# A change to a kernel

A Trainium2 kernel in raw Bass. Each change is traced through the code before it is run; then its result is given, and at the end why.

## The inputs

From the reference program:

~~~python
D_MODEL = 2048
BATCH = 1
SEQ = 256
DEPTH = 1
D_RNN = 2048
N_RNN_BLOCKS = 8
RNN_BLOCK = D_RNN // N_RNN_BLOCKS
CONV_WIDTH = 4
LRU_C = 8.0
N_Q_HEADS = 32
N_KV_HEADS = 4
HEAD_DIM = 64
Q_GROUP = N_Q_HEADS // N_KV_HEADS
WINDOW = 128
ATTN_BLOCK = 128
ROPE_THETA = 10000.0
D_FF = 4 * D_MODEL
RMS_EPS = 1e-6
NEG_INF = -1e30
IN_SPLITS = (D_RNN, D_RNN, N_Q_HEADS * HEAD_DIM, N_KV_HEADS * HEAD_DIM, N_KV_HEADS * HEAD_DIM, D_MODEL, D_MODEL)
IN_OFFSETS = tuple(int(o) for o in np.cumsum(IN_SPLITS)[:-1])
D_IN = int(sum(IN_SPLITS))
ATT_HEADS = 8
ATT_QK_DIM = 64
ATT_V_DIM = 2 * ATT_QK_DIM
D_ATT = ATT_HEADS * ATT_V_DIM
D_ATT_QK = ATT_HEADS * 2 * ATT_QK_DIM
Q_BLOCK = 128
D_SSM = D_MODEL // 2
SSM_GROUP = 16
SSM_GROUPS = D_SSM // SSM_GROUP
SSM_STATE = 64
DT_MIN = 1e-3
DT_MAX = 1e-1
IN_SIZES = (D_ATT_QK, D_ATT_QK, D_ATT, D_ATT, D_SSM, D_SSM, D_MODEL, D_MODEL)
N_IN = sum(IN_SIZES)
_drawn_inputs = setup_inputs
def setup_inputs(seed=0):
    out = dict(first_inputs(seed))
    for name, value in second_inputs(seed + 1).items():
        if name != "x":
            out[name + "_2"] = value
    return out
def setup_inputs(seed=0):
    import zlib
    import numpy as np
    out = dict(_drawn_inputs(seed))
    spreads = {}
    factors = {'b_rg_a': 8.0,
     'b_rg_x': 8.0,
     'attn_sinks': 3.726,
     'ln_gain_2': 8.0,
     'q_norm_gain_2': 8.0,
     'k_norm_gain_2': 8.0,
     'lambda_q1_2': 8.0,
     'lambda_k1_2': 8.0,
     'lambda_q2_2': 64.0,
     'lambda_k2_2': 64.0,
     'subln_gain_2': 64.0,
     'ssm_lambda_re_2': 64.0,
     'ssm_lambda_im_2': 64.0,
     'ssm_log_dt_2': 64.0,
     'ssm_b_re_2': 64.0,
     'ssm_b_im_2': 64.0,
     'ssm_c_re_2': 64.0,
     'ssm_c_im_2': 64.0,
     'ssm_d_2': 7.525,
     'w_glu_2': 3.001,
     'b_glu_2': 64.0}
    for name, (base, spread) in spreads.items():
        noise = np.random.default_rng([zlib.crc32(name.encode()), seed]).standard_normal(out[name].shape)
        drawn = base * np.exp(spread * noise) if base else spread * noise
        out[name] = __import__('jax').numpy.asarray(drawn.astype(out[name].dtype))
    for name, factor in factors.items():
        out[name] = (out[name] * factor).astype(out[name].dtype)
    return out
~~~

## The kernel

This version passes the check below. Parts that the changes do not touch are left out, as marked.

~~~python
from contextlib import ExitStack, contextmanager
import numpy as np
import concourse.bass as bass
from concourse import mybir
P = 128
F32 = mybir.dt.float32
F32R = mybir.dt.float32r
I32 = mybir.dt.int32
ALU = mybir.AluOpType
ACT = mybir.ActivationFunctionType
AX = mybir.AxisListType
ds = bass.ds
SEQ, D, DFF = 256, 2048, 8192
TT = SEQ // P
KT = D // P
NC = 512
QPC = NC // P
RING = 4
LEAD = RING - 1
NH = D // NC
# ... lines 21 to 32 left out
        self.eng, self.sem, self.base, self.n, self.at, self.per = eng, sem, 0, 0, None, 0
    def mark(self, ins):
        ins.then_inc(self.sem, 1)
        self.n += 1
        return ins
# ... lines 38 to 47 left out
        self.at, self.per, self.n = i, per, 0
# ... lines 49 to 51 left out
        self.at, self.n = None, 0
FIRST_ROWS = [("norm_mix_pre", 16), ("conv_w", 64), ("conv_b", 16), ("b_rg_a", 16), ("b_rg_x", 16)]
SECOND_ROWS = [("lru_lambda", 16), ("norm_mlp_pre", 16), ("ln_gain_2", 16), ("ssm_d_2", 8), ("b_glu_2", 8),
               ("ssm_lambda_re_2", 32), ("ssm_lambda_im_2", 32)]
def columns(rows):
    at, out = 0, {}
# ... lines 58 to 62 left out
COL1, COL2 = columns(FIRST_ROWS), columns(SECOND_ROWS)
def griffin_block_then_ssm_block(nc, a, inv_freq, out):
    with ExitStack() as ctx:
        def sb(name, shape, dt=F32):
# ... lines 67 to 73 left out
        def sem(name):
            return ctx.enter_context(nc.semaphore(name))
# ... lines 76 to 78 left out
        h_hi = sb("h_hi", [P, KT, SEQ], F32R)
        h_lo = sb("h_lo", [P, KT, SEQ], F32R)
        slab_dg, slab_dgr = two_views("slab_dg", [P, 2 * KT, SEQ])
        slab_d, slab_g = slab_dg[:, 0:KT, :], slab_dg[:, KT:2 * KT, :]
# ... lines 83 to 87 left out
        stg = sb("stg", [P, TT, NC])
        tmp = sb("tmp", [P, TT, NC])
        tmp2 = sb("tmp2", [P, TT, NC])
        pt1 = sb("pt1", [P, P])
        pt2 = sb("pt2", [P, P])
        ident = sb("ident", [P, P])
        cosb = sb("cosb", [P, TT, 32])
        sinb = sb("sinb", [P, TT, 32])
# ... lines 96 to 99 left out
        v_tok = sb("v_tok", [P, TT, SEQ])
        sinks = sb("sinks", [P, 32])
        mask = sb("mask", [P, 3 * P])
        ssq = sb("ssq", [P, TT, NH])
# ... lines 104 to 121 left out
        acc = [ps(f"acc{n}", [P, 2 * NC]) for n in range(2)]
        tps = ps("tps", [P, 2 * NC])
        side = [ps(f"side{n}", [P, NC]) for n in range(2)]
        raw_landed = [sem(f"raw_landed{s}") for s in range(RING)]
        acc_free = [sem(f"acc_free{n}") for n in range(2)]
# ... lines 127 to 135 stand in the diff
        e_lam_ready, lam_ready = sem("e_lam_ready"), sem("lam_ready")
        a_chain, v_chain, g_chain = sem("a_chain"), sem("v_chain"), sem("g_chain")
        sq_ready, ms_ready, rstd_ready = sem("sq_ready"), sem("ms_ready"), sem("rstd_ready")
        x_new, row_ready, row_copied = sem("x_new"), sem("row_ready"), sem("row_copied")
        sc_ready, sc_read, neg_ready = sem("sc_ready"), sem("sc_read"), sem("neg_ready")
        exp_ready, pt_done, pt_copied = sem("exp_ready"), sem("pt_done"), sem("pt_copied")
        pv_done, att_out = sem("pv_done"), sem("att_out")
# ... lines 143 to 149 stand in the diff
        b_copied, c_ready, c_turned = sem("b_copied"), sem("c_ready"), sem("c_turned")
        c_copied = sem("c_copied")
# ... lines 152 to 162 left out
        w_in, w_up, w_down = a["w_in"][0], a["w_mlp_up"][0], a["w_mlp_down"][0]
# ... lines 164 to 166 left out
        o_k = 3 * D
# ... lines 168 to 172 left out
        S = KT // 2
        K8 = 8
        PAIR = S + K8 // 2
        U_KV, U_QX = 0, 1
        U_YR = U_QX + 2 * NH
# ... lines 178 to 180 left out
        U_END = U_MLP + 8 * NH
        U_U = U_END
        U_ZS = U_U + 2
        U_Q = U_ZS + 2
        U_GLU = U_Q + 8
# ... lines 186 to 188 left out
        G_U, G_ZS, G_Q, G_GLU = U_U * S, U_ZS * S, U_Q * S, U_GLU * S
# ... lines 190 to 192 left out
        T_K, T_QX = NH, NH + 1
        T_MIX = T_QX + 2 * NH
        T_MLP_IN = T_MIX + NH
        T_MLP = T_MLP_IN + NH
        T_N2 = T_MLP + 4 * NH
        T_A = T_N2 + NH
        T_B = T_A + 2 * NH
        H_X, H_ATT, H_MIX, H_MLP_IN, H_MLP = 0, NH, 2 * NH, 3 * NH, 4 * NH
# ... lines 201 to 229 left out
        def span(i, stride, const, n=1):
            return slice(const, const + n) if i is None else ds(i * stride + const, n)
        block = ctx.enter_context(nc.Block())
        @block.sync
# ... lines 234 to 252 stand in the diff
                src = weights[k0 * P:(k0 + 2) * P, col]
                sp.dma_start(raw[:, s % RING, :, :], src.rearrange("(t p) n -> p t n", p=P)).then_inc(raw_landed[s % RING], 16)
            def unit(weights, col, g0, k_tiles=KT, k0=0):
                for s in range(k_tiles // 2):
# ... lines 257 to 263 stand in the diff
            with sp.Fori(1, 3) as i:
                for j in range(2):
                    unit(w_in, ds(past(i, 2 * NC, o_yr + j * NC), NC), past(i, 2 * S, (U_YR + j) * S))
            with sp.Fori(1, NH + 1) as i:
# ... lines 268 to 303 left out
        def _(pool):
# ... lines 305 to 332 left out
            for n in range(5):
                pool.wait_ge(ms_ready, n + 1)
                pool.tensor_tensor(small[:, 6:8], small[:, 4:6], neg_half[:, 0:2], ALU.pow).then_inc(rstd_ready, 1)
# ... lines 336 to 342 stand in the diff
                            for b in range(2):
# ... lines 344 to 349 left out
                    pool.dma_start(slab_f[:, 0:8, :].rearrange("p k c -> p (k c)"),
                                   a["norm_mix_post"].broadcast_to([P, D])).then_inc(post_landed, 16)
                    pool.dma_start(slab_f[:, 8:16, :].rearrange("p k c -> p (k c)"),
                                   a["norm_mlp_post"].broadcast_to([P, D])).then_inc(post_landed, 16)
# ... lines 354 to 394 left out
        x_tok = slab_i[:, :, :].rearrange("p (t k) c -> p t (k c)", t=TT)
        e_tok = slab_e[:, :, :].rearrange("p (t k) c -> p t (k c)", t=TT)
# ... lines 397 to 404 left out
        rstd, half_rstd = small[:, 6:8], small[:, 10:12]
        row = t_low
        def tok(bank):
            return bank[:, :].rearrange("p (t n) -> p t n", t=TT)
        def feat(bank):
            return bank[:, :].rearrange("p (k c) -> p k c", c=SEQ)
        def x_bank(c, b):
            if c % 2 == 0:
                return tps[:, b * SEQ:(b + 1) * SEQ]
            return side[b // 2][:, b % 2 * SEQ:(b % 2 + 1) * SEQ]
# ... lines 415 to 424 left out
        def _(act):
            chain = Chain(act, a_chain)
            def settle():
                act.wait_ge(ident_ready, 1)
            def split_hi(i, stride, const, j):
                act.wait_ge(raw_landed[j % RING], lin(i, stride // RING * 16, 16 * ((const + j) // RING + 1)))
                if i is not None or const + j >= RING:
                    act.wait_ge(pe_used, lin(i, stride, const + j - LEAD))
                nc.scalar.activation(w_hi[:, j % RING], raw[:, j % RING], ACT.Copy).then_inc(hi_ready, 1)
            def steps(i, stride, const, hooks=None, subgroups=S, start=0):
                for j in range(start, subgroups):
                    split_hi(i, stride, const, j + LEAD)
                    for f in (hooks or {}).get(j, []):
                        f()
            def unit_over(i, stride, const):
                act.wait_ge(pe_used, lin(i, stride, const + S))
            def evac_hi(dest, t_index, scale=1.0):
                act.wait_ge(tps_ready, t_index)
                settle()
                if isinstance(scale, float):
                    nc.scalar.activation(dest, feat(tps), ACT.Copy, scale=scale).then_inc(tps_hi, 1)
                    return
                for b in range(QPC):
# ... lines 448 to 475 stand in the diff
                nc.scalar.activation(pi2[:, 1, :], pi2[:, 0, :], ACT.Sin, scale=0.5).then_inc(sin_ready, 1)
            def exponentials():
                act.wait_ge(lam_exp, 1)
# ... lines 479 to 491 stand in the diff
                    settle()
                    nc.scalar.activation(k_c[:, :].unsqueeze(1), k_t[:, span(i, 1, c), :], ACT.Copy)
                    nc.scalar.activation(q_c, feat(tps), ACT.Copy).then_inc(tps_free, 1)
                def exps(h):
# ... lines 496 to 499 left out
                    nc.scalar.activation(prob[h % 2][:, 0:P], prob[h % 2][:, 0:P], ACT.Exp, bias=att[:, h, 2:3],
                                         accum_out=att[:, h, 4:5])
                    nc.scalar.activation(prob[h % 2][:, P:], prob[h % 2][:, P:], ACT.Exp, bias=att[:, h, 3:4],
                                         accum_out=att[:, h, 5:6]).then_inc(exp_ready, 1)
                def pt_copy(h):
# ... lines 505 to 507 left out
                    nc.scalar.activation(prob_t[h % 2], tps[:, 0:3 * P], ACT.Copy).then_inc(pt_copied, 1)
# ... lines 509 to 512 left out
                    places.append(((at + TURN_AFTER[units] + 1) // 2, lambda h=h: pt_copy(h)))
# ... lines 514 to 538 stand in the diff
                nc.scalar.activation(slab_er[:, c * QPC:(c + 1) * QPC, :], a4, ACT.Copy).then_inc(y_hi_ready, 1)
            for c in range(NH):
                u = U_YR + c
                def gates():
# ... lines 543 to 548 left out
                    for m in range(QPC):
                        ins = nc.scalar.activation(i4[:, m, :], side[m // 2][:, m % 2 * SEQ:(m % 2 + 1) * SEQ], ACT.Tanh,
                                                   scale=0.5, bias=half_b[:, KT + c * QPC + m:KT + c * QPC + m + 1])
# ... lines 552 to 566 left out
                if c:
# ... lines 568 to 576 stand in the diff
                steps(i, 4 * S, u * S, hooks)
                if n % 2 == 0:
                    unit_over(i, 4 * S, u * S)
                    if n == 2:
# ... lines 581 to 587 stand in the diff
            with act.Fori(0, NH - 1) as i:
# ... lines 589 to 593 left out
            for c in range(NH):
                u = U_OUT + c
                steps(None, 0, u * S, {3: [lambda: mix_high(None, NH - 1)]} if c == 0 else None)
                unit_over(None, 0, u * S)
                for t in range(TT):
# ... lines 599 to 617 stand in the diff
            act.wait_ge(rstd_ready, 3)
            with act.Fori(0, NH) as f:
                for n in range(8):
# ... lines 621 to 623 left out
                    if n < 4:
                        unit_over(f, 8 * S, (U_MLP + n) * S)
                        act.wait_ge(stg_ready, f * 4 + (T_MLP + n))
                        for t in range(TT):
                            ins = nc.scalar.activation(tmp[:, t, :], tok(acc[(U_MLP + n) % 2])[:, t, :], ACT.Relu,
                                                       scale=rstd[:, t:t + 1])
# ... lines 630 to 632 left out
            for t in range(TT):
                ins = nc.scalar.activation(slab_h[:, 8 * t:8 * t + 8, :].rearrange("p k c -> p (k c)"), e_tok[:, t, :], ACT.Square,
                                           accum_out=ssq[:, t, 0:1])
            ins.then_inc(sq_ready, 1)
# ... lines 637 to 641 left out
            ln_gain = pt2[:, COL2["ln_gain_2"]:COL2["ln_gain_2"] + KT]
            for c in range(NH):
                if c >= 2:
                    steps(None, 0, G_U, None, c - 1, start=c - 2)
# ... lines 646 to 653 stand in the diff
                act.wait_ge(z_ready, c + 1)
                nc.scalar.activation(tmp[:, :, :], stg[:, :, :], ACT.Tanh, scale=0.5).then_inc(tanh_ready, 1)
            def ks(i, c):
                settle()
                for j in range(4):
                    ins = nc.scalar.activation(k_round[:, j, :], t_row, ACT.Identity,
                                               scale=s5p[:, 7, span(i, 8, 4 * c + j)], bias=c_round)
# ... lines 661 to 681 left out
            def c_copy(i, c):
                act.wait_ge(c_turned, lin(i, 2, c + 1))
                nc.scalar.activation(c_t[:, 0, :], tps[:, 2 * P:3 * P], ACT.Copy)
                nc.scalar.activation(c_t[:, 1:3, :], tps[:, 2 * P:4 * P].rearrange("p (n c) -> p n c", n=2), ACT.Copy,
                                     scale=-1.0).then_inc(c_copied, 1)
# ... lines 687 to 798 left out
        def _(dve):
            chain = Chain(dve, v_chain)
            V = nc.vector
            def split_lo(i, stride, const, j):
                dve.wait_ge(hi_ready, lin(i, stride, const + j + 1))
                V.tensor_tensor(w_lo[:, j % RING], raw[:, j % RING], w_hi[:, j % RING].bitcast(F32), ALU.subtract)\
                    .then_inc(lo_ready, 1)
            def steps(i, stride, const, hooks=None, subgroups=S, start=0):
                for j in range(start, subgroups):
                    split_lo(i, stride, const, j + LEAD)
                    for f in (hooks or {}).get(j, []):
                        f()
            def unit_over(i, stride, const):
                dve.wait_ge(pe_used, lin(i, stride, const + S))
            def evac_lo(hi, lo, hi_index, scale=1.0):
                dve.wait_ge(tps_hi, hi_index)
                if isinstance(scale, float):
                    V.scalar_tensor_tensor(lo, feat(tps), scale, hi.bitcast(F32), ALU.mult, ALU.subtract)\
                        .then_inc(tps_free, 1)
                    return
                for b in range(QPC):
                    ins = V.scalar_tensor_tensor(lo[:, b, :], tps[:, b * SEQ:(b + 1) * SEQ], scale[:, b:b + 1],
                                                 hi[:, b, :].bitcast(F32), ALU.mult, ALU.subtract)
                ins.then_inc(tps_free, 1)
            def mean_square(columns, sq_index):
                dve.wait_ge(sq_ready, sq_index)
                if columns > 1:
                    chain.link(V.tensor_reduce(small[:, 8:10], ssq[:, :, 0:columns], AX.X, ALU.add))
                    src = small[:, 8:10]
                else:
                    src = ssq[:, :, 0]
                V.tensor_scalar(small[:, 4:6], src, 1.0 / D, EPS, ALU.mult, ALU.add).then_inc(ms_ready, 1)
            def reduce_angle(x, k, r):
                chain.link(V.tensor_scalar(k, x, 1.0 / TWO_PI, ROUND, ALU.mult, ALU.add))
                chain.link(V.tensor_scalar(k, k, ROUND, None, ALU.subtract))
                chain.link(V.scalar_tensor_tensor(r, k, -PI_A, x, ALU.mult, ALU.add))
# ... lines 835 to 850 stand in the diff
                chain.link(V.tensor_scalar(lru[:, 2, :], lam, -1.0, None, ALU.mult))
                chain.link(V.tensor_tensor(lru[:, 0, :], lam, lru[:, 2, :], ALU.max))
                dve.wait_ge(side_landed, 64)
# ... lines 854 to 860 left out
                chain.mark(V.tensor_scalar(half_b[:, :], pt1[:, COL1["b_rg_a"]:COL1["b_rg_a"] + 32], 0.5, None, ALU.mult))
                reduce_angle(pi2[:, 2, :], pi2[:, 3, :], pi2[:, 0, :]).then_inc(ang_ready, 1)
            def cosines_and_lambda():
                dve.wait_ge(sin_ready, 1)
# ... lines 865 to 870 stand in the diff
                log_dt = s5p[:, 10:12, :].rearrange("p a t -> p (a t)").rearrange("p (t h) -> p t h", h=2)
# ... lines 872 to 885 left out
            def softplus():
# ... lines 887 to 901 left out
            def rotate(bank, heads, t, dest, twice):
# ... lines 903 to 909 left out
                for d in dest:
                    chain.mark(V.tensor_tensor(d[:, :, 0, :], xc[:, :, 0, :], xs[:, :, 1, :], ALU.subtract))
                    ins = V.tensor_tensor(d[:, :, 1, :], xc[:, :, 1, :], xs[:, :, 0, :], ALU.add)
# ... lines 913 to 920 stand in the diff
                ins = rotate(tok(acc[0]), 4, t, [both[:, :, e] for e in range(2)], t == TT - 1)
            ins.then_inc(stg_ready, 1)
            dve.wait_ge(stg_ready, T_K + 1)
            dve.sem_inc(acc_free[0], 1)
            def rotate_q(i, c):
                unit_over(i, 2 * S, (U_QX + 2 * c) * S)
                if i is None:
                    dve.wait_ge(tps_ready, T_K + 1)
# ... lines 929 to 934 left out
            def attention(i, c, units):
# ... lines 936 to 946 left out
                def finish(h):
# ... lines 948 to 951 left out
                    if h == 0:
                        dve.wait_ge(tps_ready, lin(i, 2, 2 * c + T_QX + 1))
# ... lines 954 to 957 left out
                    ins.then_inc(att_out if h < 7 else stg_ready, 1)
                places = []
                for h in range(8):
                    at = SCORES_AT[units][h]
# ... lines 962 to 967 stand in the diff
            steps(None, 0, U_QX * S)
            rotate_q(None, 0)
            with dve.Fori(0, NH - 1) as i:
# ... lines 971 to 981 stand in the diff
            def conv(c, taps):
                dve.wait_ge(acc_free[0], c + 2)
                chain.wait()
                for k in taps:
# ... lines 986 to 998 left out
                        chain.wait()
# ... lines 1000 to 1006 stand in the diff
                at = slice(c * QPC, (c + 1) * QPC)
                dve.wait_ge(y_hi_ready, c + 1)
                chain.mark(V.tensor_tensor(slab_ir[:, at, :], a4, slab_er[:, at, :].bitcast(F32), ALU.subtract))
            for c in range(NH):
# ... lines 1011 to 1031 left out
                             5: conv_b, 6: [states]}
                else:
# ... lines 1034 to 1039 stand in the diff
                u = U_MIX + 4 * c + n
                steps(i, 4 * S, u * S, hooks)
                if n % 2:
                    unit_over(i, 4 * S, u * S)
                    dve.wait_ge(acc_free[(u - 1) % 2], lin(i, 2, (u - 1) // 2 + 1))
                    V.scalar_tensor_tensor((tmp2 if n == 1 else tmp)[:, :, :], tmp[:, :, :], 1.0, tok(acc[u % 2]),
                                           ALU.add, ALU.mult).then_inc(acc_free[u % 2], 1)
                if n == 3:
                    dve.wait_ge(acc_free[u % 2], lin(i, 2, u // 2 + 1))
                    dve.wait_ge(tps_ready, lin(i, 1, T_MIX + c))
# ... lines 1050 to 1062 left out
            for c in range(NH):
# ... lines 1064 to 1066 left out
                dve.wait_ge(sq_ready, c + 2)
                dve.wait_ge(post_landed, 48)
                V.tensor_tensor(e_tok[:, :, at], tok(acc[u % 2]), post[:, 0:1, at].broadcast_to([P, TT, NC]), ALU.mult)\
                    .then_inc(acc_free[u % 2], 1)
            def residual(c, scaled):
                at = slice(c * NC, (c + 1) * NC)
                for t in range(TT):
# ... lines 1074 to 1086 stand in the diff
            dve.wait_ge(rstd_ready, 2)
            mlp_gain = pt2[:, COL2["norm_mlp_pre"]:COL2["norm_mlp_pre"] + KT]
            for c in range(NH):
                residual(c, e_tok)
# ... lines 1091 to 1094 left out
            dve.sem_inc(stg_ready, NH)
            dve.wait_ge(x_new, 4)
# ... lines 1097 to 1160 left out
            def b_bar():
# ... lines 1162 to 1173 left out
                V.memset(v_tok[:, 0, :], 0.0).then_inc(t_ready, 1)
            for c in range(NH):
                if c >= 2:
                    steps(None, 0, G_U, None, c - 1, start=c - 2)
                x_low(c, H_N2, ln_gain)
            mean_square(NH, 8)
            steps(None, 0, G_U, {4: [s5_angles]}, start=2)
# ... lines 1181 to 1187 stand in the diff
                V.tensor_tensor(u_feat[:, c * QPC:(c + 1) * QPC, :], feat(acc[(U_U + c) % 2]), rows, ALU.mult)\
                    .then_inc(acc_free[(U_U + c) % 2], 1)
            def z_out(c):
# ... lines 1191 to 1193 left out
                V.tensor_tensor(xc4, feat(acc[(U_ZS + c) % 2]), rows, ALU.mult).then_inc(z_ready, 1)
                dve.wait_ge(z_ready, c + 1)
                dve.sem_inc(acc_free[(U_ZS + c) % 2], 1)
# ... lines 1197 to 1380 left out
        def _(pe):
            T = nc.tensor
            def unit(i, g_stride, g0, u_stride, u, hi, lo, by_feature=False, hooks=None, before=None, k_tiles=KT):
                par = u % 2
                hooks, before = hooks or {}, before or {}
                if i is not None or u >= 2:
                    pe.wait_ge(acc_free[par], lin(i, u_stride // 2, u // 2))
                for s in range(k_tiles // 2):
                    for f in before.get(s, []):
                        f()
                    pe.wait_ge(lo_ready, lin(i, g_stride, g0 + s + 1))
                    for e in range(2):
                        k = 2 * s + e
                        first, last = k == 0, k == k_tiles - 1
                        wh, wl = w_hi[:, s % RING, e, :], w_lo[:, s % RING, e, :]
                        if by_feature:
                            for m in range(QPC):
                                o = acc[par][:, m * SEQ:(m + 1) * SEQ]
                                c = slice(m * P, (m + 1) * P)
                                T.matmul(o, wh[:, c], hi[:, k, :], start=first and m % 2 == 0, stop=False,
                                         skip_group_check=True)
                                T.matmul(o, wh[:, c], lo[:, k, :], start=False, stop=False, skip_group_check=True)
                                ins = T.matmul(o, wl[:, c], hi[:, k, :], start=False, stop=last, skip_group_check=True)
                        else:
                            for t in range(TT):
                                o = acc[par][:, t * NC:(t + 1) * NC]
                                c = slice(t * P, (t + 1) * P)
                                T.matmul(o, hi[:, k, c], wh, start=first, stop=False)
                                T.matmul(o, hi[:, k, c], wl, start=False, stop=False)
                                ins = T.matmul(o, lo[:, k, c], wh, start=False, stop=last)
                        if e == 1:
                            ins.then_inc(pe_used, 1)
                        for f in hooks.get(k, []):
                            f()
            def turn(i, stride, t_index, blocks=QPC):
                pe.wait_ge(stg_ready, lin(i, stride, t_index + 1))
                if i is not None or t_index:
                    pe.wait_ge(tps_free, lin(i, stride, t_index))
                for t in range(TT):
                    for b in range(blocks):
# ... lines 1421 to 1435 stand in the diff
                                          x_tok[:, t, c * NC + b * P:c * NC + (b + 1) * P], ident[:, :])
                ins.then_inc(tps_ready, 1)
            pe.wait_ge(ident_ready, 1)
            pe.wait_ge(rows_landed, 16 * (len(FIRST_ROWS) + len(SECOND_ROWS)))
# ... lines 1440 to 1447 stand in the diff
                        pe.wait_ge(tps_free, lin(i, 2, 2 * c + T_QX + 1))
# ... lines 1449 to 1462 left out
                def by_v(h):
# ... lines 1464 to 1471 left out
                    T.matmul(tps[:, at + 64:at + P], pt[:, 2 * P:3 * P], v[1], start=False, stop=True).then_inc(pv_done, 1)
                places = [(2, lambda: turn(i, 2, T_QX + 2 * c))]
                for h in range(8):
                    at = SCORES_AT[units][h]
                    places.append((at, lambda h=h: scores(h)))
# ... lines 1477 to 1483 stand in the diff
                beside_xr, beside_q = attention(i, 0, 2)
                beside_q.setdefault(KT - 2, []).append(lambda: turn(i, 2, T_QX + 1))
                unit(i, 2 * S, (U_QX + 1) * S, 2, U_QX + 1, h_hi, h_lo, by_feature=True, hooks=beside_xr)
# ... lines 1487 to 1515 left out
            for c in range(NH):
                unit(None, 0, (U_OUT + c) * S, 0, U_OUT + c, slab_dr, slab_gr,
                     hooks={5: [lambda: turn(None, 0, T_MIX + NH - 1)]} if c == 0 else None,
                     before={6: [lambda: pe.wait_ge(tps_free, T_MIX + NH)]} if c == 0 else None)
            for c in range(NH):
                turn_x(c, T_MLP_IN, 0)
            pe.wait_ge(tps_free, T_MLP_IN + NH)
            with pe.Fori(0, NH) as f:
                for n in range(8):
                    hooks = {5: [lambda c=n - 1: turn(f, 4, T_MLP + c)]} if 1 <= n <= 4 else None
                    before = {6: [lambda: pe.wait_ge(tps_free, f * 4 + (T_MLP + 4))]} if n == 4 else None
                    hi, lo = (h_hi, h_lo) if n < 4 else (slab_dr, slab_gr)
# ... lines 1528 to 1545 stand in the diff
            def turn_b(i, c):
# ... lines 1547 to 1658 left out
~~~

## The check

Each version is built for the chip and then run in the instruction-level simulator with its race detector on. The run must end, and the outputs must be finite and agree with the reference within bounds. A version can fail by a data race, a semaphore race, a deadlock, NaN or inf, wrong values, a read of memory that it has not written, or a refusal by the build. The simulator fills memory that was never written with NaN and refuses most reads of bytes that still belong to an earlier tile.

## Change 1, to the kernel above

~~~diff
--- before.py
+++ after.py
@@ -127,9 +127,10 @@
         hi_ready, lo_ready, pe_used = sem("hi_ready"), sem("lo_ready"), sem("pe_used")
         stg_ready, tps_ready, tps_hi = sem("stg_ready"), sem("tps_ready"), sem("tps_hi")
         tps_free = sem("tps_free")
-        x_landed, rows_landed, side_landed = sem("x_landed"), sem("rows_landed"), sem("side_landed")
+        rows_landed, side_landed = sem("rows_landed"), sem("side_landed")
         post_landed, lam_landed, b_landed = sem("post_landed"), sem("lam_landed"), sem("b_landed")
         out_landed = sem("out_landed")
+        x_landed = [sem(f"x_landed{c}") for c in range(NH)]
         ident_ready, pt_ready, cols_ready = sem("ident_ready"), sem("pt_ready"), sem("cols_ready")
         mask_ready, mask2_ready, v_ready = sem("mask_ready"), sem("mask2_ready"), sem("v_ready")
         ang_ready, sin_ready, lam_exp = sem("ang_ready"), sem("sin_ready"), sem("lam_exp")
@@ -143,7 +144,7 @@
         rgw_landed = [sem(f"rgw_landed{n}") for n in range(2)]
         conv_ready, rg_done, w_ready = sem("conv_ready"), sem("rg_done"), sem("w_ready")
         d_ready, root_ready, y_ready = sem("d_ready"), sem("root_ready"), sem("y_ready")
-        y_hi_ready = sem("y_hi_ready")
+        y_hi_ready, gelu_ready = sem("y_hi_ready"), sem("gelu_ready")
         z_ready, tanh_ready, zs_ready = sem("z_ready"), sem("tanh_ready"), sem("zs_ready")
         s5_ang, s5_trig, t_ready = sem("s5_ang"), sem("s5_trig"), sem("t_ready")
         u_tile_ready, b_ready, b_turned = sem("u_tile_ready"), sem("b_ready"), sem("b_turned")
@@ -234,19 +235,6 @@
         def _(sp):
             x_in = a["x"][0].rearrange("(t p) d -> p t d", p=P)
             x_view = slab_i[:, :, :].rearrange("p (t k) c -> p t (k c)", t=TT)
-            sp.dma_start(x_view, x_in).then_inc(x_landed, 16)
-            for rows, tile in ((FIRST_ROWS, 0), (SECOND_ROWS, 1)):
-                at = 0
-                for name, n in rows:
-                    src = a[name]
-                    if name == "conv_w":
-                        src = src[0].rearrange("w (r c) -> (w r) c", c=P)
-                    elif len(src.shape) == 3:
-                        src = src[0].rearrange("(r g) s -> r (g s)", g=2)
-                    else:
-                        src = src[0].rearrange("(r c) -> r c", c=P)
-                    sp.dma_start(stg[at:at + n, tile, 0:P], src).then_inc(rows_landed, 16)
-                    at += n
             def load(weights, col, k0, g, s):
                 if not isinstance(g, int) or g >= RING:
                     sp.wait_ge(lo_ready, g - LEAD)
@@ -257,7 +245,13 @@
                     load(weights, col, k0 + 2 * s, g0 + s, s)
             def past(i, stride, const):
                 return i * stride + (const - stride)
-            unit(w_in, slice(o_k, o_k + NC), U_KV * S)
+            for c in range(NH):
+                at = slice(c * NC, (c + 1) * NC)
+                sp.dma_start(x_view[:, :, at], x_in[:, :, at]).then_inc(x_landed[c], 16)
+                if c < LEAD:
+                    load(w_in, slice(o_k, o_k + NC), 2 * c, U_KV * S + c, c)
+            for s in range(LEAD, S):
+                load(w_in, slice(o_k, o_k + NC), 2 * s, U_KV * S + s, s)
             with sp.Fori(1, NH + 1) as i:
                 unit(w_in, ds(past(i, NC, o_q), NC), past(i, 2 * S, U_QX * S))
                 unit(w_in, ds(past(i, NC, o_xr), NC), past(i, 2 * S, (U_QX + 1) * S))
@@ -336,7 +330,7 @@
                 if n == 0:
                     for c in range(NH):
                         if c == 1:
-                            pool.wait_ge(stg_ready, NH)
+                            pool.wait_ge(tps_ready, NH)
                         if c >= 2:
                             pool.wait_ge(rg_done, c - 1)
                         for g, name in enumerate(("w_rg_a", "w_rg_x")):
@@ -448,28 +442,37 @@
                     ins = nc.scalar.activation(dest[:, b, :], tps[:, b * SEQ:(b + 1) * SEQ], ACT.Copy,
                                                scale=scale[:, b:b + 1])
                 ins.then_inc(tps_hi, 1)
-            act.wait_ge(x_landed, 16)
-            for t in range(TT):
-                ins = nc.scalar.activation(slab_d[:, 8 * t:8 * t + 8, :].rearrange("p k c -> p (k c)"), x_tok[:, t, :], ACT.Square,
-                                           accum_out=ssq[:, t, 0:1])
-            ins.then_inc(sq_ready, 1)
+            for rows, tile in ((FIRST_ROWS, 0), (SECOND_ROWS, 1)):
+                at = 0
+                for name, n in rows:
+                    src = a[name]
+                    if name == "conv_w":
+                        src = src[0].rearrange("w (r c) -> (w r) c", c=P)
+                    elif len(src.shape) == 3:
+                        src = src[0].rearrange("(r g) s -> r (g s)", g=2)
+                    else:
+                        src = src[0].rearrange("(r c) -> r c", c=P)
+                    act.dma_start(stg[at:at + n, tile, 0:P], src).then_inc(rows_landed, 16)
+                    at += n
             act.wait_ge(pt_ready, 1)
             nc.scalar.activation(pt1[:, :], tps[:, 0:P], ACT.Copy)
             nc.scalar.activation(pt2[:, :], tps[:, P:2 * P], ACT.Copy).then_inc(cols_ready, 1)
-            def h_chunk(c, t0, col):
-                if c:
-                    act.wait_ge(tps_ready, t0 + c)
+            def x_high(c, t0, col):
+                act.wait_ge(tps_ready, t0 + c + 1)
+                for b in range(QPC):
+                    at = c * QPC + b
+                    ins = nc.scalar.activation(h_hi[:, at, :], x_bank(c, b), ACT.Copy, scale=col[:, at:at + 1])
+                ins.then_inc(tps_hi, 1)
+            def x_squares(c, first_x):
+                if first_x is None:
+                    act.wait_ge(x_landed[c], 16)
+                else:
+                    act.wait_ge(x_new, first_x + c + 1)
                 for t in range(TT):
-                    ins = nc.scalar.activation(stg[:, t, :], x_tok[:, t, c * NC:(c + 1) * NC], ACT.Copy,
-                                               scale=rstd[:, t:t + 1])
-                ins.then_inc(stg_ready, 1)
-                evac_hi(h_hi[:, c * QPC:(c + 1) * QPC, :], t0 + c + 1, col[:, c * QPC:(c + 1) * QPC])
-            def first_unit(t0, const, col, hooks=None):
-                for c in range(NH):
-                    if c >= 2:
-                        steps(None, 0, const, hooks, c - 1, start=c - 2)
-                    h_chunk(c, t0, col)
-                steps(None, 0, const, hooks, start=2)
+                    ins = nc.scalar.activation(e_tok[:, t, c * NC:(c + 1) * NC], x_tok[:, t, c * NC:(c + 1) * NC],
+                                               ACT.Square, accum_out=ssq[:, t, c:c + 1])
+                if c == NH - 1:
+                    ins.then_inc(sq_ready, 1)
             def rotary_sines():
                 act.wait_ge(ang_ready, 1)
                 nc.scalar.activation(sinb[:, :, :], pi2[:, 0, :], ACT.Sin)
@@ -479,13 +482,26 @@
                 nc.scalar.activation(lam4[:, 2:4], lam4[:, 0:2], ACT.Exp)
                 nc.scalar.activation(s5p[:, 2, :], s5p[:, 9, :], ACT.Exp).then_inc(lam_exp, 1)
                 nc.scalar.activation(lru[:, 1, :], lru[:, 0, :], ACT.Exp, scale=-1.0).then_inc(e_lam_ready, 1)
-            for j in range(LEAD):
-                split_hi(None, 0, 0, j)
+            def row_copy(index):
+                act.wait_ge(row_ready, index)
+                nc.scalar.activation(row[:, :], side[0][:, 0:SEQ], ACT.Copy).then_inc(row_copied, 1)
+            mix_gain = pt1[:, COL1["norm_mix_pre"]:COL1["norm_mix_pre"] + KT]
+            x_high(0, 0, mix_gain)
+            split_hi(None, 0, 0, 0)
+            split_hi(None, 0, 0, 1)
+            x_high(1, 0, mix_gain)
+            split_hi(None, 0, 0, 2)
+            hooks = {0: [lambda: x_squares(0, None), lambda: x_squares(1, None)], 1: [lambda: x_squares(2, None), lambda: x_squares(3, None)],
+                     4: [rotary_sines], 5: [exponentials]}
+            for c in range(2, NH):
+                x_high(c, 0, mix_gain)
+                steps(None, 0, U_KV * S, hooks, c - 1, start=c - 2)
+            steps(None, 0, U_KV * S, hooks, start=2)
+            unit_over(None, 0, U_KV * S)
             act.wait_ge(rstd_ready, 1)
-            first_unit(0, U_KV * S, pt1[:, COL1["norm_mix_pre"]:COL1["norm_mix_pre"] + KT],
-                       {3: [rotary_sines], 5: [exponentials]})
-            unit_over(None, 0, U_KV * S)
-            nc.scalar.activation(v_tok[:, :, :], tok(acc[0])[:, :, SEQ:2 * SEQ], ACT.Copy).then_inc(v_ready, 1)
+            for t in range(TT):
+                ins = nc.scalar.activation(v_tok[:, t, :], tok(acc[0])[:, t, SEQ:2 * SEQ], ACT.Copy, scale=rstd[:, t:t + 1])
+            ins.then_inc(v_ready, 1)
             def attention(i, c, units):
                 def q_copy():
                     act.wait_ge(tps_ready, lin(i, 2, 2 * c + T_QX + 1))
@@ -514,25 +530,19 @@
                 return placed(places, S, units)
             def y_att_high(i, c):
                 evac_hi(slab_fr[:, span(i, QPC, QPC * c, QPC), :], lin(i, 2, 2 * c + T_QX + 2))
-            def xr_out(i, c):
-                unit_over(i, 2 * S, (U_QX + 1 + 2 * c) * S)
-                settle()
-                nc.scalar.activation(slab_d[:, span(i, QPC, QPC * c, QPC), :], feat(acc[0]), ACT.Copy).then_inc(acc_free[0], 1)
             def k_copy():
                 act.wait_ge(tps_ready, T_K + 1)
                 nc.scalar.activation(k_t[:, :, :], feat(tps), ACT.Copy).then_inc(tps_free, 1)
-            steps(None, 0, U_QX * S, {5: [k_copy]})
+            steps(None, 0, U_QX * S, {3: [lambda: row_copy(1)], 5: [k_copy]})
             with act.Fori(0, NH - 1) as i:
                 (beside_xr, beside_q), _ = attention(i, 0, 2)
                 steps(i, 2 * S, (U_QX + 1) * S, beside_xr)
-                beside_q[0] = [lambda: xr_out(i, 0)] + beside_q.get(0, [])
                 beside_q.setdefault(S - 1, []).append(lambda: y_att_high(i, 0))
                 steps(i, 2 * S, (U_QX + 2) * S, beside_q)
             (beside_xr,), late = attention(None, NH - 1, 1)
             steps(None, 0, (U_QX + 2 * NH - 1) * S, beside_xr)
             for f in late:
                 f()
-            xr_out(None, NH - 1)
             y_att_high(None, NH - 1)
             def y_high(c):
                 act.wait_ge(y_ready, 2 * c + 2)
@@ -568,9 +578,9 @@
                     steps(None, 0, u * S, {0: [lambda: y_high(c - 1)], 2: [gates], 3: [decays], 4: [root]})
                 else:
                     steps(None, 0, u * S, {4: [gates], 5: [decays, root]})
-                unit_over(None, 0, u * S)
-                nc.scalar.activation(slab_d[:, c * QPC:(c + 1) * QPC, :], feat(acc[u % 2]), ACT.Gelu_apprx_tanh)\
-                    .then_inc(acc_free[u % 2], 1)
+                act.wait_ge(acc_free[u % 2], u // 2 + 1)
+                at = slice(c * QPC, (c + 1) * QPC)
+                nc.scalar.activation(slab_d[:, at, :], slab_d[:, at, :], ACT.Gelu_apprx_tanh).then_inc(gelu_ready, 1)
             y_high(NH - 1)
             def mix_unit(i, c, n, hooks=None):
                 u = U_MIX + 4 * c + n
@@ -581,7 +591,9 @@
                         act.wait_ge(acc_free[(u - 1) % 2], lin(i, 2, (u - 1) // 2 + 1))
                     else:
                         act.wait_ge(stg_ready, lin(i, 1, T_MIX + c))
-                    nc.scalar.activation(tmp[:, :, :], tok(acc[u % 2]), ACT.Tanh, scale=0.5).then_inc(acc_free[u % 2], 1)
+                    for t in range(TT):
+                        ins = nc.scalar.activation(tmp[:, t, :], tok(acc[u % 2])[:, t, :], ACT.Tanh, scale=half_rstd[:, t:t + 1])
+                    ins.then_inc(acc_free[u % 2], 1)
             def mix_high(i, c):
                 evac_hi(slab_dr[:, span(i, QPC, QPC * c, QPC), :], lin(i, 1, T_MIX + c + 1), 0.5)
             mix_unit(None, 0, 0)
@@ -599,19 +611,6 @@
                     ins = nc.scalar.activation((tmp, tmp2)[c % 2][:, t, :], tok(acc[u % 2])[:, t, :], ACT.Square,
                                                accum_out=ssq[:, t, c:c + 1])
                 ins.then_inc(sq_ready, 1)
-            def x_high(c, t0, col):
-                act.wait_ge(tps_ready, t0 + c + 1)
-                for b in range(QPC):
-                    at = c * QPC + b
-                    ins = nc.scalar.activation(h_hi[:, at, :], x_bank(c, b), ACT.Copy, scale=col[:, at:at + 1])
-                ins.then_inc(tps_hi, 1)
-            def x_squares(c, first_x):
-                act.wait_ge(x_new, first_x + c + 1)
-                for t in range(TT):
-                    ins = nc.scalar.activation(e_tok[:, t, c * NC:(c + 1) * NC], x_tok[:, t, c * NC:(c + 1) * NC],
-                                               ACT.Square, accum_out=ssq[:, t, c:c + 1])
-                if c == NH - 1:
-                    ins.then_inc(sq_ready, 1)
             for c in range(NH):
                 x_high(c, T_MLP_IN, pt2[:, COL2["norm_mlp_pre"]:COL2["norm_mlp_pre"] + KT])
                 x_squares(c, 0)
@@ -646,8 +645,7 @@
                 x_high(c, T_N2, ln_gain)
                 x_squares(c, NH)
             steps(None, 0, G_U, start=2)
-            act.wait_ge(row_ready, 1)
-            nc.scalar.activation(row[:, :], side[0][:, 0:SEQ], ACT.Copy).then_inc(row_copied, 1)
+            row_copy(2)
             steps(None, 0, G_U + S, {1: [s5_trig_]})
             for c in range(2):
                 steps(None, 0, G_ZS + c * S)
@@ -835,16 +833,13 @@
                 chain.link(V.scalar_tensor_tensor(r, k, -PI_B, r, ALU.mult, ALU.add))
                 chain.link(V.scalar_tensor_tensor(r, k, -PI_C, r, ALU.mult, ALU.add))
                 return V.tensor_scalar(r, r, SAFE_PI, -SAFE_PI, ALU.min, ALU.max)
-            mean_square(1, 1)
-            for j in range(LEAD):
-                split_lo(None, 0, 0, j)
-            def first_unit(hi_index, const, col, hooks=None):
-                for c in range(NH):
-                    if c >= 2:
-                        steps(None, 0, const, hooks, c - 1, start=c - 2)
-                    at = slice(c * QPC, (c + 1) * QPC)
-                    evac_lo(h_hi[:, at, :], h_lo[:, at, :], hi_index + c, col[:, at])
-                steps(None, 0, const, hooks, start=2)
+            def x_low(c, hi_index, col):
+                dve.wait_ge(tps_hi, hi_index + c + 1)
+                for b in range(QPC):
+                    at = c * QPC + b
+                    ins = V.scalar_tensor_tensor(h_lo[:, at, :], x_bank(c, b), col[:, at:at + 1],
+                                                 h_hi[:, at, :].bitcast(F32), ALU.mult, ALU.subtract)
+                ins.then_inc(tps_free, 1)
             def rotary_angles():
                 dve.wait_ge(cols_ready, 1)
                 lam = pt2[:, COL2["lru_lambda"]:COL2["lru_lambda"] + KT]
@@ -865,6 +860,11 @@
                 chain.link(V.tensor_tensor(pi2[:, 4, :], pi2[:, 1, :], pi2[:, 1, :], ALU.mult))
                 chain.link(V.tensor_scalar(cosb[:, :, :].rearrange("p t f -> p (t f)"), pi2[:, 4, :], -2.0, 1.0,
                                            ALU.mult, ALU.add))
+                dve.wait_ge(rstd_ready, 1)
+                chain.mark(V.tensor_scalar(half_rstd, rstd, 0.5, None, ALU.mult))
+                for t in range(TT):
+                    for b in (cosb, sinb):
+                        chain.mark(V.tensor_scalar(b[:, t, :], b[:, t, :], rstd[:, t:t + 1], None, ALU.mult))
                 dve.wait_ge(lam_landed, 160)
                 chain.mark(V.tensor_scalar(half_glu[:, :], pt2[:, COL2["b_glu_2"]:COL2["b_glu_2"] + 8], 0.5, None, ALU.mult))
                 chain.mark(V.tensor_scalar(sub_gain[:, :], sub_gain[:, :], 0.5 * (1.0 - 0.2), None, ALU.mult))
@@ -913,8 +913,19 @@
                     if d is not dest[-1] or not twice:
                         chain.mark(ins)
                 return ins
-            first_unit(H_X + 1, U_KV * S, pt1[:, COL1["norm_mix_pre"]:COL1["norm_mix_pre"] + KT],
-                       {3: [rotary_angles], 4: [cosines_and_lambda], 6: [softplus]})
+            mix_gain = pt1[:, COL1["norm_mix_pre"]:COL1["norm_mix_pre"] + KT]
+            dve.wait_ge(cols_ready, 1)
+            x_low(0, H_X, mix_gain)
+            split_lo(None, 0, 0, 0)
+            split_lo(None, 0, 0, 1)
+            x_low(1, H_X, mix_gain)
+            split_lo(None, 0, 0, 2)
+            hooks = {2: [lambda: mean_square(NH, 1)], 3: [rotary_angles], 5: [cosines_and_lambda], 6: [softplus]}
+            for c in range(2, NH):
+                x_low(c, H_X, mix_gain)
+                steps(None, 0, U_KV * S, hooks, c - 1, start=c - 2)
+            steps(None, 0, U_KV * S, hooks, start=2)
+            dve.sem_inc(stg_ready, NH)
             dve.wait_ge(v_ready, 1)
             for t in range(TT):
                 both = stg[:, t, :].rearrange("p (h e u f) -> p h e u f", e=2, u=2, f=32)
@@ -962,6 +973,12 @@
                     places.append(((at + 1) // 2, lambda h=h: soft(h)))
                     places.append(((at + BY_V_AFTER[units] + 1) // 2, lambda h=h: finish(h)))
                 return placed(places, S, units)
+            def xr_out(i, c):
+                unit_over(i, 2 * S, (U_QX + 1 + 2 * c) * S)
+                rows_ = row[:, :].unsqueeze(1).broadcast_to([P, QPC, SEQ])
+                if i is not None:
+                    dve.wait_ge(row_copied, 1)
+                V.tensor_tensor(slab_d[:, span(i, QPC, QPC * c, QPC), :], feat(acc[0]), rows_, ALU.mult).then_inc(acc_free[0], 1)
             def y_att_low(i, c):
                 at = span(i, QPC, QPC * c, QPC)
                 evac_lo(slab_fr[:, at, :], slab_hr[:, at, :], lin(i, 1, H_ATT + c + 1))
@@ -971,11 +988,13 @@
                 with chain.loop(i, NH - 1, 39):
                     (beside_xr, beside_q), _ = attention(i, 0, 2)
                     steps(i, 2 * S, (U_QX + 1) * S, beside_xr)
+                    beside_q[0] = [lambda: xr_out(i, 0)] + beside_q.get(0, [])
                     beside_q.setdefault(S - 1, []).append(lambda: y_att_low(i, 0))
                     steps(i, 2 * S, (U_QX + 2) * S, beside_q)
                     rotate_q(i, 1)
             (beside_xr,), late = attention(None, NH - 1, 1)
             steps(None, 0, (U_QX + 2 * NH - 1) * S, beside_xr)
+            xr_out(None, NH - 1)
             for f in late:
                 f()
             y_att_low(None, NH - 1)
@@ -1000,7 +1019,7 @@
                     else:
                         ins.then_inc(conv_ready, 1)
             def y_product(c):
-                dve.wait_ge(acc_free[(U_YR + c) % 2], (U_YR + c) // 2 + 1)
+                dve.wait_ge(gelu_ready, c + 1)
                 dve.wait_ge(y_ready, 2 * c + 1)
                 V.tensor_tensor(a4, slab_d[:, c * QPC:(c + 1) * QPC, :], rec4, ALU.mult).then_inc(y_ready, 1)
             def y_low(c):
@@ -1034,6 +1053,10 @@
                     hooks = {0: [lambda: conv(0, (3, 2))], 1: [lambda: conv(0, (1, 0))], 5: [decay], 6: conv_a,
                              7: conv_b + [states]}
                 steps(None, 0, (U_YR + c) * S, hooks)
+                u = U_YR + c
+                unit_over(None, 0, u * S)
+                rows_ = row[:, :].unsqueeze(1).broadcast_to([P, QPC, SEQ])
+                V.tensor_tensor(slab_d[:, c * QPC:(c + 1) * QPC, :], feat(acc[u % 2]), rows_, ALU.mult).then_inc(acc_free[u % 2], 1)
             y_product(NH - 1)
             y_low(NH - 1)
             def mix_unit(i, c, n, hooks=None):
@@ -1074,13 +1097,6 @@
                     ins = V.scalar_tensor_tensor(x_tok[:, t, at], scaled[:, t, at], rstd[:, t:t + 1], x_tok[:, t, at],
                                                  ALU.mult, ALU.add)
                 ins.then_inc(x_new, 1)
-            def x_low(c, hi_index, col):
-                dve.wait_ge(tps_hi, hi_index + c + 1)
-                for b in range(QPC):
-                    at = c * QPC + b
-                    ins = V.scalar_tensor_tensor(h_lo[:, at, :], x_bank(c, b), col[:, at:at + 1],
-                                                 h_hi[:, at, :].bitcast(F32), ALU.mult, ALU.subtract)
-                ins.then_inc(tps_free, 1)
             dve.wait_ge(acc_free[0], U_MLP // 2 + 1)
             dve.wait_ge(acc_free[1], U_MLP // 2)
             mean_square(NH, 5)
@@ -1181,7 +1197,7 @@
             dve.wait_ge(rstd_ready, 5)
             V.tensor_scalar(half_rstd, rstd, 0.5, None, ALU.mult)
             dve.sem_inc(stg_ready, NH)
-            dve.wait_ge(row_copied, 1)
+            dve.wait_ge(row_copied, 2)
             rows = row[:, :].unsqueeze(1).broadcast_to([P, QPC, SEQ])
             def u_out(c):
                 unit_over(None, 0, G_U + c * S)
@@ -1421,15 +1437,13 @@
                         ins = T.transpose(tps[:, b * SEQ + t * P:b * SEQ + (t + 1) * P], stg[:, t, b * P:(b + 1) * P],
                                           ident[:, :])
                 ins.then_inc(tps_ready, 1)
-            def chunks_as_they_come(t0):
-                def of(c):
-                    pe.wait_ge(tps_free, t0 + c + 1)
-                    if c < NH - 1:
-                        turn(None, 0, t0 + c + 1)
-                return {2 * c: [lambda c=c: of(c)] for c in range(NH)}
             def turn_x(c, t0, first_x):
-                pe.wait_ge(x_new, first_x + c + 1)
-                pe.wait_ge(tps_free, t0 + max(c - 1, 0))
+                if first_x is None:
+                    pe.wait_ge(x_landed[c], 16)
+                else:
+                    pe.wait_ge(x_new, first_x + c + 1)
+                if t0 or c >= 2:
+                    pe.wait_ge(tps_free, t0 + max(c - 1, 0))
                 for t in range(TT):
                     for b in range(QPC):
                         ins = T.transpose(x_bank(c, b)[:, t * P:(t + 1) * P],
@@ -1440,8 +1454,19 @@
             T.transpose(tps[:, 0:P], stg[:, 0, 0:P], ident[:, :])
             T.transpose(tps[:, P:2 * P], stg[:, 1, 0:P], ident[:, :]).then_inc(pt_ready, 1)
             pe.wait_ge(cols_ready, 1)
-            turn(None, 0, 0)
-            unit(None, 0, U_KV * S, 0, U_KV, h_hi, h_lo, before=chunks_as_they_come(0))
+            def x_as_it_comes(c, t0, first_x):
+                pe.wait_ge(tps_free, t0 + c + 1)
+                if c < NH - 2:
+                    turn_x(c + 2, t0, first_x)
+            def rstd_row(index):
+                pe.wait_ge(rstd_ready, index)
+                for t in range(TT):
+                    ins = T.matmul(side[0][:, t * P:(t + 1) * P], rstd[:, t:t + 1].broadcast_to([P, P]), ident[:, :],
+                                   start=True, stop=True)
+                ins.then_inc(row_ready, 1)
+            for c in range(2):
+                turn_x(c, 0, None)
+            unit(None, 0, U_KV * S, 0, U_KV, h_hi, h_lo, before={4 * c // 2: [lambda c=c: x_as_it_comes(c, 0, None)] for c in range(NH)})
             def attention(i, c, units):
                 def scores(h):
                     if h == 0:
@@ -1477,7 +1502,7 @@
                     places.append((min(at + TURN_AFTER[units], units * KT - 1), lambda h=h: turn_p(h)))
                     places.append((min(at + BY_V_AFTER[units], units * KT - 1), lambda h=h: by_v(h)))
                 return placed(places, KT, units)[0]
-            unit(None, 0, U_QX * S, 0, U_QX, h_hi, h_lo, hooks={9: [lambda: turn(None, 0, T_K)]})
+            unit(None, 0, U_QX * S, 0, U_QX, h_hi, h_lo, hooks={5: [lambda: rstd_row(1)], 9: [lambda: turn(None, 0, T_K)]})
             pe.wait_ge(tps_free, T_K + 1)
             pe.wait_ge(mask_ready, 1)
             with pe.Fori(0, NH - 1) as i:
@@ -1528,18 +1553,8 @@
                     unit(f, 8 * S, (U_MLP + n) * S, 8, U_MLP + n, hi, lo, hooks=hooks, before=before)
             for c in range(2):
                 turn_x(c, T_N2, NH)
-            def x_as_it_comes(c):
-                pe.wait_ge(tps_free, T_N2 + c + 1)
-                if c < NH - 2:
-                    turn_x(c + 2, T_N2, NH)
-            def rstd_row():
-                pe.wait_ge(rstd_ready, 5)
-                for t in range(TT):
-                    ins = T.matmul(side[0][:, t * P:(t + 1) * P], rstd[:, t:t + 1].broadcast_to([P, P]), ident[:, :],
-                                   start=True, stop=True)
-                ins.then_inc(row_ready, 1)
-            unit(None, 0, G_U, 0, U_U, h_hi, h_lo, by_feature=True, hooks={14: [rstd_row]},
-                 before={2 * c: [lambda c=c: x_as_it_comes(c)] for c in range(NH)})
+            unit(None, 0, G_U, 0, U_U, h_hi, h_lo, by_feature=True, hooks={14: [lambda: rstd_row(5)]},
+                 before={2 * c: [lambda c=c: x_as_it_comes(c, T_N2, NH)] for c in range(NH)})
             unit(None, 0, G_U + S, 0, U_U + 1, h_hi, h_lo, by_feature=True)
             for c in range(2):
                 unit(None, 0, G_ZS + c * S, 0, U_ZS + c, h_hi, h_lo, by_feature=True)
~~~

### Trace

1. The hunks in order.
   - Semaphores: `x_landed` becomes a list of NH = 4; `gelu_ready` is new.
   - SP: x arrives in four column chunks, interleaved with the first `load` calls. The row DMAs leave SP.
   - Pool: `stg_ready, NH` becomes `tps_ready, NH`.
   - ACT: row DMAs into `stg`; `x_high`, `x_squares` and `row_copy` used at the start; `v_tok` scaled by `rstd`; `xr_out` gone; Gelu in place on `slab_d`; mix Tanh scaled by `half_rstd`.
   - DVE: `x_low` at the start, `mean_square(NH, 1)`, cos/sin scaled by `rstd`, `xr_out` and the yr product by `row`, `sem_inc(stg_ready, NH)`, `row_copied` 2.
   - PE: `turn_x` for the first norm, and `rstd_row(1)` at k = 5 of U_QX.

2. Algebra. Does every consumer of the now unnormalised h get its rstd? The splits are xr, yr, q, k, v and two gates.
   - q and k pass through `rotate`, whose `cosb[:, t, :]` and `sinb[:, t, :]` are multiplied by `rstd[:, t:t+1]`. Partition is token there, as `"(t p) d -> p t d"` gives.
   - v gets `scale=rstd[:, t:t + 1]`. xr and yr are feature-major and are multiplied by `row`, whose column n is rstd of token n. yr is scaled before Gelu, as it must be.
   - The gates use `half_rstd`, and even n alone takes Tanh. The odd units multiply y products, which need no such factor.
   
   All seven parts are covered.

3. SP loads. For c = 0, 1, 2 the call is `load(w_in, ..., 2 * c, c, c)`; then s = 3..7 with k0 = 2s. Slots are s % 4, and g = 4 waits lo_ready 1. These are the same k0, g and slot as `unit` produced. Each x chunk has its own semaphore and is waited at 16, so no partial count of another DMA can satisfy it.

4. Row DMAs. Heights are 16+64+16+16+16 = 128 and 16+16+16+8+8+32+32 = 128, so both transposes read fully written rows. PE waits 16·12 = 192, the whole total. ACT then waits `pt_ready`, with nothing of its own ahead that PE needs.

5. Is `pt1` safe as ACT's own scale operand, given that the Trainium skill (VectorE page) warns of stale same-engine scalar reads? `x_high(0)` waits tps_ready 1. PE issues `turn_x(0)` only after `cols_ready` 1, which the later `pt2` copy raises. The read is ordered through PE. DVE waits `cols_ready` too.

6. Transposes and banks. PE: turn_x(0) into tps and turn_x(1) into side, with no `tps_free` wait at t0 = 0.
   - s = 0: waits tps_free 1, then turn_x(2) rewrites tps.
   - s = 2: waits tps_free 2, then turn_x(3) rewrites side.
   - s = 4 waits 3 and s = 6 waits 4.
   
   DVE reads a bank only after `tps_hi` c+1, so ACT and DVE are never in one bank together. h chunk c covers k = 4c..4c+3, that is s = 2c and 2c+1, so the operands exist.

7. Progress through U_KV. ACT splits 0, 1, x_high(1), split 2, x_high(2), split 3 and squares 0, 1. x_high(3) needs tps_ready 4, hence PE past s = 1, hence lo_ready 2. DVE has given 3 by then. ACT step 1 splits 4 (pe_used 1) and finishes the squares. DVE step 2 needs hi_ready 6, from ACT step 2, then sq_ready 1, already due at step 1. ACT step 4 waits `ang_ready` from DVE step 3. DVE step 5 waits `sin_ready` and `rstd_ready` 1; its hi_ready 9 precedes ACT's `exponentials`. ACT's wait for `lam_exp` comes after that split. No cycle.

8. Pool's changed wait: could the gate-weight DMA overwrite x while ACT squares it? Where that DMA lands is left out. Pool has passed ms_ready 1, which follows sq_ready 1 and therefore every square. `tps_ready` 4 covers the PE reads. Both readers of x are done whichever buffer it is.

9. In-place scaling of cos. The cos write is under `chain.link`, and sin is behind `sin_ready`. The scaled writes are only marked. The later chain users (`softplus`, `rotate`) are partly left out; the printed Chain counts each mark in `n`, so a later chain wait includes them. The bodies of those waits are not visible.

10. stg_ready counts. DVE adds 4, the K rotation gives 5, and `turn(T_K)` waits 5. No earlier value is waited on now. `tps_ready` after four turns is 4, so K's turn makes 5 = T_K + 1. `tps_hi` is 4 = H_ATT, and `sq_ready` is still 1.

11. `rstd_row(1)`. side[0] was last read by x_low(3), and PE waited tps_free 4 at s = 6. The lhsT is a broadcast F32 column and the rhs is `ident`; two separate column ranges with start=True need no accumulation between them. ACT copies at step 3, whose split waits pe_used 8+6-3 = 11, that is PE's s = 2, after which the k = 5 hook runs. Could the first `scores` overwrite side[0] before the copy? PE waits tps_free 5, raised by `k_copy` at ACT step 5, after the row copy in ACT's strict FIFO. That closes the reuse.

12. `row` is `t_low`, and must live from here to the last yr unit. The users of `t_low` are left out; the name and printed uses place it in the second block. Nothing printed writes it in between.

13. `xr_out` on DVE. acc_free[0] goes 1 (K), then 2..5 for u = 2, 4, 6, 8. `conv(c)` waits c+2, which is the completion of the very write it reads, so the same-engine read is guarded. The first trip waits row_copied 1.

14. Does DVE blocking in `unit_over` starve PE? In the last xr unit it now stands before the `late` functions. A DVE place is late when (at+1)//2 ≥ 8, so at ≥ 15. PE clamps its places to k = 15, and `ins.then_inc(pe_used, 1)` comes before the hooks of k = 15. PE reaches the full count without any late DVE work. The same arithmetic serves step 0 of `beside_q`: k = 14 maps to step 7, still inside the xr unit.

15. yr units. u = 9: acc_free[1] has 4 from the q units, and DVE makes 5 = 9//2+1. u = 10: acc_free[0] goes from 5 to 6. ACT waits exactly these, runs Gelu in place and raises `gelu_ready` c+1; `y_product(c)` waits that. DVE overwrites the xr chunk after its conv; its own queue does not order the two, but the chain from `conv_ready` through PE's gates and ACT to DVE's `w_ready` wait does. PE's gate hooks are left out; the conv and state work visible in DVE's steps is issued before the new wait, so the visible part makes no cycle.

16. Mix. `half_rstd` is rewritten only after rstd_ready 5, while `rstd` changes at 2; the gates read the copy, so they keep the first norm's value. `row_copy(2)` and `row_copied` 2 match the second increments. `x_squares(c, 0)` takes the `else` arm, since 0 is not None.

17. Weighing. No fault was found in ordering, counts or algebra. The riskiest new access is `row` in side[0] and `t_low`: the PSUM side is closed by `pe.wait_ge(tps_free, T_K + 1)`, the SBUF side rests partly on lines left out. Next is DVE's `unit_over` before `late`, closed by the increment standing ahead of the hooks. The forecast is that the version passes.

Verdict before the run: it passes the check (chance of passing: 84 in 100).

### Result

The version passed the check. It also gave the right result on a Trainium2 chip.

## Why change 1 passed

A near version failed with a semaphore race:

~~~text
SemaphoreRace: PE (I-7671) waits for semaphore $113 x_landed >= 16, which can be met by SP (I-52) (incremented it to 16) and also by SP (I-58) (incremented it to 64): on hardware the wait may pass after either.
~~~

From that version to this one:

~~~diff
--- before.py
+++ after.py
@@ -128,7 +128,8 @@
         stg_ready, tps_ready, tps_hi = sem("stg_ready"), sem("tps_ready"), sem("tps_hi")
         tps_free = sem("tps_free")
-        x_landed, rows_landed, side_landed = sem("x_landed"), sem("rows_landed"), sem("side_landed")
+        rows_landed, side_landed = sem("rows_landed"), sem("side_landed")
         post_landed, lam_landed, b_landed = sem("post_landed"), sem("lam_landed"), sem("b_landed")
         out_landed = sem("out_landed")
+        x_landed = [sem(f"x_landed{c}") for c in range(NH)]
         ident_ready, pt_ready, cols_ready = sem("ident_ready"), sem("pt_ready"), sem("cols_ready")
         mask_ready, mask2_ready, v_ready = sem("mask_ready"), sem("mask2_ready"), sem("v_ready")
@@ -247,5 +248,5 @@
             for c in range(NH):
                 at = slice(c * NC, (c + 1) * NC)
-                sp.dma_start(x_view[:, :, at], x_in[:, :, at]).then_inc(x_landed, 16)
+                sp.dma_start(x_view[:, :, at], x_in[:, :, at]).then_inc(x_landed[c], 16)
                 if c < LEAD:
                     load(w_in, slice(o_k, o_k + NC), 2 * c, U_KV * S + c, c)
@@ -465,5 +466,5 @@
             def x_squares(c, first_x):
                 if first_x is None:
-                    act.wait_ge(x_landed, 16 * NH)
+                    act.wait_ge(x_landed[c], 16)
                 else:
                     act.wait_ge(x_new, first_x + c + 1)
@@ -1439,5 +1440,5 @@
             def turn_x(c, t0, first_x):
                 if first_x is None:
-                    pe.wait_ge(x_landed, 16 * NH if c == NH - 1 else 16 * (c + 1))
+                    pe.wait_ge(x_landed[c], 16)
                 else:
                     pe.wait_ge(x_new, first_x + c + 1)
~~~

The easiest break was the arrival of x in four chunks. SP issues `sp.dma_start(x_view[:, :, at], x_in[:, :, at])` four times with nothing ordering the completions of the four transfers, while PE's `turn_x` needs one chunk at a time.

The line that keeps it right is `.then_inc(x_landed[c], 16)` with `pe.wait_ge(x_landed[c], 16)`. Each semaphore gets one increment of 16, so only chunk c's own DMA can satisfy the wait.

The near version put all four on one `x_landed`, a total of 64. Its message says PE's wait for 16 "can be met by SP (I-52) (incremented it to 16) and also by SP (I-58) (incremented it to 64)". PE could then transpose a chunk that had not fully landed. ACT's wait for `16 * NH` was the whole total; the message names only PE's wait.

The rule comes from the message and from the Trainium skill's page "DMA: Bandwidth & Descriptors": with two DMAs in flight on one semaphore, the later one's early engine completions can fill the count, and completion is not FIFO per issuing engine. `rows_landed` is also shared, by 12 DMAs, but PE waits for all 192.

The trace in hindsight. The forecast was right. Step 3 decided it: each chunk "has its own semaphore and is waited at 16, so no partial count of another DMA can satisfy it". Step 17 ranked `row` as the riskiest access and did not return to this point. Step 8 holds for the c = 0 gate load too: `ms_ready` 1 follows `x_low(3)`, which waits `tps_hi` 4, hence `tps_ready` 4.

Steps 8, 9, 12 and 15 rested partly on left-out lines: the gate loads' target, the chain waits, the other users of `t_low`, and PE's gate hooks. The pass settles these for the checker, and the correct chip result is consistent with it.

To carry over. When one load is split into several DMAs and a consumer waits for the parts one at a time, check that each part has its own semaphore; a shared one is sound only for a wait on the full total, or where each increment the wait does not count is ordered after the wait or after the increments it counts.
